# A change to a kernel

A Trainium2 kernel in raw Bass. Each change is traced through the code before it is run; then its result is given, and at the end why.

## The inputs

From the reference program:

~~~python
D_MODEL = 1024
BATCH = 1
SEQ = 1024
DEPTH = 1
CHUNK = 64
PLE_DIM = 256
EPS = 1e-6
LRU_WIDTH = D_MODEL // 2
LRU_BLOCKS = 8
LRU_BLOCK = LRU_WIDTH // LRU_BLOCKS
CONV_WIDTH = 4
LRU_C = 8.0
N_Q_HEADS = 8
N_KV_HEADS = 2
HEAD_DIM = 64
Q_GROUP = N_Q_HEADS // N_KV_HEADS
WINDOW = 128
WINDOW_CHUNKS = WINDOW // CHUNK
ATTN_WIDTH = N_Q_HEADS * HEAD_DIM
KV_WIDTH = N_KV_HEADS * HEAD_DIM
MIX_WIDTH = LRU_WIDTH + ATTN_WIDTH
IN_WIDTH = 2 * LRU_WIDTH + ATTN_WIDTH + 2 * KV_WIDTH
D_FF = 4 * D_MODEL
NEG_INF = -1e30
kernel_name = "hymba_rglru_swa_sink_alibi_block"
_drawn_inputs = setup_inputs
def setup_inputs(seed: int = 0) -> dict:
    key = jax.random.key(seed)
    ks = jax.random.split(key, 24)
    f32 = jnp.float32
    def nrm(k, shape, scale):
        return jax.random.normal(k, shape, f32) * scale
    def gain(k, shape):
        return 1.0 + 0.05 * jax.random.normal(k, shape, f32)
    a0 = jax.random.uniform(ks[10], (DEPTH, LRU_WIDTH), f32, 0.9, 0.999)
    base = a0 ** (1.0 / LRU_C)
    lam = jnp.log(base) - jnp.log1p(-base)
    return {
        "x": nrm(ks[0], (BATCH, SEQ, D_MODEL), 1.0),
        "p": nrm(ks[1], (DEPTH, BATCH, SEQ, PLE_DIM), 1.0),
        "g_mix": gain(ks[2], (DEPTH, D_MODEL)),
        "w_in": nrm(ks[3], (DEPTH, D_MODEL, IN_WIDTH), D_MODEL ** -0.5),
        "w_conv": nrm(ks[4], (DEPTH, CONV_WIDTH, LRU_WIDTH), CONV_WIDTH ** -0.5),
        "b_conv": nrm(ks[5], (DEPTH, LRU_WIDTH), 0.02),
        "w_lru_a": nrm(ks[6], (DEPTH, LRU_BLOCKS, LRU_BLOCK, LRU_BLOCK), LRU_BLOCK ** -0.5),
        "b_lru_a": nrm(ks[7], (DEPTH, LRU_WIDTH), 0.02),
        "w_lru_i": nrm(ks[8], (DEPTH, LRU_BLOCKS, LRU_BLOCK, LRU_BLOCK), LRU_BLOCK ** -0.5),
        "b_lru_i": nrm(ks[9], (DEPTH, LRU_WIDTH), 0.02),
        "lru_lambda": lam,
        "sinks": nrm(ks[11], (DEPTH, N_Q_HEADS), 0.5),
        "g_lru_out": gain(ks[12], (DEPTH, LRU_WIDTH)),
        "g_attn_out": gain(ks[13], (DEPTH, ATTN_WIDTH)),
        "w_out": nrm(ks[14], (DEPTH, MIX_WIDTH, D_MODEL), MIX_WIDTH ** -0.5),
        "g_ffn": gain(ks[15], (DEPTH, D_MODEL)),
        "w_ff1": nrm(ks[16], (DEPTH, D_MODEL, D_FF), D_MODEL ** -0.5),
        "w_ff2": nrm(ks[17], (DEPTH, D_FF, D_MODEL), D_FF ** -0.5),
        "g_ple": gain(ks[18], (DEPTH, D_MODEL)),
        "w_ple_gate": nrm(ks[19], (DEPTH, D_MODEL, D_MODEL), D_MODEL ** -0.5),
        "w_ple_proj": nrm(ks[20], (DEPTH, PLE_DIM, D_MODEL), PLE_DIM ** -0.5),
        "g_final": gain(ks[21], (D_MODEL,)),
    }
def setup_inputs(seed=0):
    import zlib
    import numpy as np
    out = dict(_drawn_inputs(seed))
    spreads = {}
    factors = {'b_lru_a': 21.369, 'b_lru_i': 8.0, 'g_ple': 25.929}
    for name, (base, spread) in spreads.items():
        noise = np.random.default_rng([zlib.crc32(name.encode()), seed]).standard_normal(out[name].shape)
        drawn = base * np.exp(spread * noise) if base else spread * noise
        out[name] = __import__('jax').numpy.asarray(drawn.astype(out[name].dtype))
    for name, factor in factors.items():
        out[name] = (out[name] * factor).astype(out[name].dtype)
    return out
~~~

## The kernel

This version passes the check below. Parts that the changes do not touch are left out, as marked.

~~~python
from contextlib import ExitStack
import numpy as np
import concourse.bass as bass
from concourse import mybir
F32 = mybir.dt.float32
F32R = mybir.dt.float32r
ALU = mybir.AluOpType
ACT = mybir.ActivationFunctionType
AX = mybir.AxisListType
P = 128
SEQ = 1024
D = 1024
KD = D // P
HALF = SEQ // 2
LRU = D // 2
LT = LRU // P
ATT = D // 2
HD = 64
# ... lines 19 to 22 left out
FF = 4 * D
# ... lines 24 to 27 left out
PAD = CHUNK
PIECE = 2048
HP = PIECE // 2
QP = HP // 2
STAGES = 4
IN_PIECES = IN_W // 256
OUT_PIECES = 4
FF_BLOCK = 256
FF_BLOCKS = FF // FF_BLOCK
GATE_PIECES = D // 256
# ... lines 38 to 44 stand in the diff
L0 = IN_GROUPS
A0 = L0 + L_GROUPS
MAIN_GROUPS = A0 + A_GROUPS
IN_BANKS = 4
# ... lines 49 to 51 left out
H_MIX, H_LRU, H_ATT, H_PLE = 0, 16, 24, 32
SS_MIX, SS_LRU, SS_ATT, SS_FFN, SS_PLE, SS_FIN = 0, 2, 4, 6, 8, 10
SQ_TILES = [8, 8, 4, 4, 4, 4, 8, 8, 8, 8] + [KD] * len(PARTS)
SQ_BY = [sum(SQ_TILES[:n + 1]) for n in range(len(SQ_TILES))]
RING = 2
POOL_OUT, DVE_OUT = (6, 7), (0, 1, 2, 3, 4, 5)
OUT_AT = {14: ((0, 0), (1, 0)), 15: ((2, 0), (3, 0)), 16: ((4, 0),), 17: ((5, 0),), 18: ((6, 0),), 19: ((7, 0),),
# ... lines 59 to 64 stand in the diff
                  ("g_final", KD), ("sinks", 8)):
    VEC[_name] = slice(sum(v.stop - v.start for v in VEC.values()), sum(v.stop - v.start for v in VEC.values()) + _n)
NVEC = sum(v.stop - v.start for v in VEC.values())
def build(nc, x, p, vectors, gates_w, w_in, w_out, w_ff1, w_ff2, w_ple_gate, w_ple_proj, alibi, out):
    ctx = ExitStack()
    with ctx:
        KB = 1024
        base = -(-(nc.sbuf_base) // 32) * 32
        def at(name, offset, shape, dt=F32):
            return nc.alloc_sbuf_tensor_at(name, shape, dt, offset=base + offset)
        def sem(name):
            return ctx.enter_context(nc.semaphore(name))
        XT, HH, HL, WH, WL, ST = 0, 32 * KB, 64 * KB, 96 * KB, 112 * KB, 128 * KB
        T, Y, G, Q = 144 * KB, 160 * KB, 176 * KB, 192 * KB
        KV = 208 * KB
        xT = at("xT", XT, [P, KD, SEQ])
        h_hi = at("h_hi", HH, [P, KD, SEQ], F32R)
        h_lo = at("h_lo", HL, [P, KD, SEQ], F32R)
        w_hi = at("w_hi", WH, [P, 2, PIECE], F32R)
        w_lo = at("w_lo", WL, [P, 2, PIECE], F32R)
        stage = at("stage", ST, [P, STAGES, HP])
# ... lines 86 to 103 left out
        prob = at("prob", G, [P, 2, 1024])
        probT = at("probT", G + 8 * KB, [P, 1024])
        bias = at("bias", G + 12 * KB, [P, 512])
        r_ffn = at("r_ffn", KV, [P, SEQ])
        raw = ((at("raw00", G, [P, LT, HALF]), at("raw01", T, [P, LT, HALF])),
               (at("raw10", T + 8 * KB, [P, LT, HALF]), at("raw11", Q, [P, LT, HALF])))
# ... lines 110 to 115 stand in the diff
        pw_hi = at("pw_hi", Q, [P, PIECE], F32R)
        pw_lo = at("pw_lo", Q + 8 * KB, [P, PIECE], F32R)
        pw_raw = at("pw_raw", Q + 8 * KB, [P, PIECE])
        kept = at("kept", Y, [P, KD, HALF])
        gt = at("gt", G, [P, 2, HALF])
        r_fin = at("r_fin", KV, [P, SEQ])
        sq2 = at("sq2", G + 4 * KB, [P, RING, HALF])
        acc2 = at("acc2", KV + 4 * (PAD + SEQ), [P, SEQ])
# ... lines 124 to 133 left out
        relu = at("relu", KV + 2 * 4 * (PAD + SEQ), [P, 2, HALF])
        nsink, eps, lam = (small[n] for n in ("nsink", "eps", "lam"))
        nmax, smax, esink, den = (small[n] for n in ("nmax", "smax", "esink", "den"))
        (v_mix, v_conv, v_bconv, v_ba, v_bi, v_lam, v_lru, v_att, v_ffn, v_ple, v_fin, sink) = (
            vec[:, VEC[n]] for n in VEC)
        c_tanh, c_exp = lam[:, 4, :], lam[:, 5, :]
        bank = [ctx.enter_context(nc.psum_tensor(f"bank{i}", [P, HALF], F32)) for i in range(8)]
        x_in = [sem(f"x_in{i}") for i in range(8)]
        stage_in = [sem(f"stage_in{i}") for i in range(STAGES)]
        gw_high, gw_split, gx_high, gx_low = (sem(n) for n in ("gw_high", "gw_split", "gx_high", "gx_low"))
        vec_in, gatew_in, bias_in, p_in = sem("vec_in"), sem("gatew_in"), sem("bias_in"), sem("p_in")
        pw_in, pw_high, pw_ready, pp_kept = sem("pw_in"), sem("pw_high"), sem("pw_ready"), sem("pp_kept")
        first_w_in, first_x_in, last_done = sem("first_w_in"), sem("first_x_in"), sem("last_done")
        first_high, first_low = sem("first_high"), sem("first_low")
        out_ready = [sem(f"out_ready{k}") for k in range(KD)]
        out_done = [sem(f"out_done{pair}") for pair in range(KD // 2)]
        consts, w_split, sq_used, p_ready, pool_chain = (
            sem(n) for n in ("consts", "w_split", "sq_used", "p_ready", "pool_chain"))
        main_done, gates_done, ss_done, vt_done, s_done, pt_done, o_done, ff1_done, ff2_done, gate_done, ple_done = (
            sem(n) for n in ("main_done", "gates_done", "ss_done", "vt_done", "s_done", "pt_done", "o_done",
                             "ff1_done", "ff2_done", "gate_done", "ple_done"))
        w_high, h_high, sq_done, rms_done, lam_exp, gates_sig, lru_tanh, lru_exp, lru_root = (
            sem(n) for n in ("w_high", "h_high", "sq_done", "rms_done", "lam_exp", "gates_sig", "lru_tanh",
                             "lru_exp", "lru_root"))
        gelu_done, vt_read, exp_done, pt0_read, u_high, pp_high, gate_sig, x_scaled = (
            sem(n) for n in ("gelu_done", "vt_read", "exp_done", "pt0_read", "u_high", "pp_high", "gate_sig",
                             "x_scaled"))
        dve_chain, lam_abs, lam_ready, h_ready, main_free, conv_done, lru_m2, state_done = (
            sem(n) for n in ("dve_chain", "lam_abs", "lam_ready", "h_ready", "main_free", "conv_done", "lru_m2",
                             "state_done"))
        y_done, y_normed, s_read, max_done, den_done, pt1_read, o_read, pads_ready = (
            sem(n) for n in ("y_done", "y_normed", "s_read", "max_done", "den_done", "pt1_read", "o_read",
# ... lines 166 to 176 stand in the diff
            return qT[:, hf * 8:(hf + 1) * 8, j, :]
        def lx(j):
            return lane[:, j + 1, :]
# ... lines 180 to 199 left out
        def piece_free(eng, n):
            if n < IN_PIECES:
                eng.wait_ge(main_done, 4 * (n + 1))
            elif n < IN_PIECES + 2:
                eng.wait_ge(main_done, L0 + 8 * (n - IN_PIECES + 1))
            else:
                eng.wait_ge(main_done, A0 + 12 + 4 * (n - IN_PIECES - 2))
# ... lines 207 to 212 left out
        def result(k, part):
            first, width = PARTS[part]
            return o_ring[:, k, first % HALF:first % HALF + width]
        def add_square(eng, n, i, ring, total):
            q = SQ_BY[n] - SQ_TILES[n] + i
            if n >= 2 and i == 0:
                eng.wait_ge(ss_done, n - 1)
            eng.wait_ge(sq_done, q + 1)
            if q >= 1:
                eng.wait_ge(sq_used, q)
            dst, src = total[:, span(n)[0]], ring_tile(ring, q)
            if i == 0:
                eng.tensor_copy(dst, src).then_inc(sq_used, 1)
            else:
                eng.tensor_tensor(dst, dst, src, ALU.add).then_inc(sq_used, 1)
        block = ctx.enter_context(nc.Block())
        @block.sync
        def _(sp):
# ... lines 231 to 234 left out
            def load_half(s, src):
                if s >= STAGES:
                    sp.wait_ge(w_split, s - STAGES + 1)
                sp.dma_start(stage[:, s % STAGES, :], src).then_inc(stage_in[s % STAGES], 16)
            def load_piece(n, w, i):
                for h in range(2):
                    load_half(2 * n + h, w[i, h])
            sp.dma_start(stage[:, 0, 0:QP], w_in[0, 0, :, 0:QP]).then_inc(first_w_in, 16)
            sp.dma_start(vec[:, :], vectors).then_inc(vec_in, 16)
            sp.dma_start(xT[:, 0, half(0)], x[0:P, half(0)]).then_inc(first_x_in, 16)
            sp.dma_start(stage[:, 0, QP:HP], w_in[0, 0, :, QP:HP]).then_inc(stage_in[0], 16)
            sp.dma_start(xT[:, 1, half(0)], x[P:2 * P, half(0)]).then_inc(x_in[0], 16)
# ... lines 247 to 251 left out
            for n in range(1, IN_PIECES):
                load_piece(n, w_in, n)
                if n == 1:
                    sp.dma_start(gate_w[:, :, :, :], gates_w).then_inc(gatew_in, 16)
            load_piece(IN_PIECES, w_out, 0)
            sp.wait_ge(y_normed, LT)
# ... lines 258 to 269 stand in the diff
            for part in range(LAST):
                for pair in range(KD // 2):
                    k = 2 * pair
                    sp.wait_ge(out_ready[k], part + 1)
                    sp.wait_ge(out_ready[k + 1], part + 1)
                    sp.dma_start(out_tiles[:, k:k + 2, tokens(part)], result(slice(k, k + 2), part)
                                 ).then_inc(out_done[pair], 16)
            for run in LAST_STORES:
                for k in range(run.start, run.stop):
                    sp.wait_ge(out_ready[k], LAST + 1)
                sp.dma_start(out_tiles[:, run, tokens(LAST)], result(run, LAST)).then_inc(last_done, 16)
            for pair in range(KD // 2):
                sp.wait_ge(out_done[pair], 16 * LAST)
            sp.wait_ge(last_done, 16 * len(LAST_STORES))
        @block.gpsimd
        def _(pool):
# ... lines 286 to 291 left out
            def low(s):
                n = s // 2
                pool.wait_ge(w_high, s + 1)
                o = (s % 2) * HP
                lo, hi = w_lo[:, slot(n), o:o + HP], w_hi[:, slot(n), o:o + HP]
                pool.tensor_tensor(lo, stage[:, s % STAGES, :], hi, ALU.subtract).then_inc(w_split, 1)
            def sums(n, ring, total):
                for i in range(SQ_TILES[n]):
                    add_square(pool, n, i, ring, total)
# ... lines 301 to 345 left out
            def ffn_low(k, hf):
                pool.wait_ge(ffn_high, KD * hf + k + 1)
                pool.tensor_tensor(h_lo[:, k, half(hf)], raw_h(k, hf), h_hi[:, k, half(hf)], ALU.subtract
                                   ).then_inc(ffn_ready, 1)
            for k in range(4):
                ffn_low(k, 0)
            low(2 * FF_FIRST)
# ... lines 353 to 367 stand in the diff
            sums(SS_PLE + 1, sq2, acc2)
            for q in range(len(PARTS) * KD):
                if q >= 2:
                    add_square(pool, SS_FIN + (q - 2) // KD, (q - 2) % KD, sq2, acc2)
                if q % 2 == 1 and q // 2 + 2 < GATE_PIECES * len(PARTS):
                    low(2 * (GATE_FIRST + 2 + q // 2))
# ... lines 374 to 377 left out
            for k in POOL_OUT:
                pool.wait_ge(out_done[k // 2], 16)
                pool.tensor_tensor(result(k, LAST), xT[:, k, tokens(LAST)], r_fin[:, tokens(LAST)], ALU.mult
# ... lines 381 to 390 stand in the diff
                o = o[:, :]
                if before is not None:
                    pe.wait_ge(main_free, before + 1)
                for k in range(kt):
                    if ready and k == 0:
                        pe.wait_ge(w_split, 2 * n + 1)
                    if ready and k == kt // 2:
                        pe.wait_ge(w_split, 2 * n + 2)
                    if h_first is not None:
                        pe.wait_ge(h_ready, h_first + k + 1)
# ... lines 401 to 404 left out
                    hh, hl = h_hi[:, k_h + k, half(hf)], h_lo[:, k_h + k, half(hf)]
                    last = passes(o, sl[0], sl[1], hh, hl, k == 0, k == kt - 1)
                last.then_inc(main_done, 1)
            def first_groups(hf):
                g = 2 * hf
                for k in range(KD):
                    if hf == 0 and k == 0:
                        pe.wait_ge(first_low, 1)
                    if hf == 0 and k in (2, 4):
                        pe.wait_ge(w_split, k // 2)
                    pe.wait_ge(h_ready, H_MIX + 8 * hf + k + 1)
                    for m in range(2):
                        c = k * 256 + m * P
                        last = passes(bank[g + m][:, :], w_hi[:, 0, c:c + P], w_lo[:, 0, c:c + P],
# ... lines 419 to 467 left out
            def turn_p(u):
                pe.wait_ge(p_ready, u + 1)
                for g in range(NKV):
# ... lines 471 to 474 left out
                    for i in range(4):
                        last = pe.transpose(bank[6 + g][:, i * P:(i + 1) * P],
                                            prob[:, u % 2, (4 * g + i) * P:(4 * g + i + 1) * P], ident[:, :])
                    last.then_inc(pt_done, 1)
            def values(u):
# ... lines 480 to 485 left out
                for cp in range(2):
                    v, c = v_win(2 * u + cp)
                    for g in range(NKV):
                        last = pe.matmul(bank[3][g * HD:(g + 1) * HD, cp * 256:(cp + 1) * 256],
# ... lines 490 to 524 left out
            for g in range(A_GROUPS):
# ... lines 526 to 528 left out
                group(A0 + g, IN_PIECES + 2 + n, LT, m, hf, LT, H_ATT + 4 * hf if n == 0 and m == 0 else None,
                      hf == 0 and m == 0)
                if g == 1:
                    sum_rows(SS_ATT + 1, acc, 5)
# ... lines 533 to 551 stand in the diff
                        q = KD * hf + m
                        o = bank[4 + q % 4][:, :]
                        pe.wait_ge(y_added, 16 * b + (q + 1))
                        for k in range(2):
                            c = k * D + m * P
                            hh, hl = u_hi[:, k, half(hf)], u_lo[:, k, half(hf)]
                            last = passes(o, w_hi[:, n2, c:c + P], w_lo[:, n2, c:c + P], hh, hl, k == 0, k == 1)
                        last.then_inc(ff2_done, 1)
            pe.sem_inc(relu_done, 4)
            pe.sem_inc(y_added, 4)
            pe.wait_ge(rms_done, SS_ATT + 2)
            pe.wait_ge(w_split, 2 * (FF_FIRST + 1))
            for hf in range(2):
                for m in range(2):
                    pe.wait_ge(relu_done, 2 * hf + m + 1)
                pe.wait_ge(main_free, A0 + (15, 16)[hf])
                for k, m in ([(k, m) for m in range(2) for k in range(KD)] if hf == 0 else
# ... lines 569 to 575 stand in the diff
                        last.then_inc(ff1_done, 1)
# ... lines 577 to 589 stand in the diff
                if q >= 2:
                    pe.wait_ge(gate_scaled, q - 1)
                else:
                    pe.wait_ge(pp_kept, 4 + q + 1)
                for k in range(KD):
                    if m == 0 and k % 4 == 0:
                        pe.wait_ge(w_split, 2 * n + 1 + k // 4)
                    if i == 0 and m == 0 and part < 2:
                        pe.wait_ge(h_ready, H_PLE + KD * part + k + 1)
                    c = k * 256 + m * P
                    last = passes(bank[q % 2][:, 0:width], w_hi[:, slot(n), c:c + P], w_lo[:, slot(n), c:c + P],
                                  h_hi[:, k, tok], h_lo[:, k, tok], k == 0, k == KD - 1)
                last.then_inc(gate_done, 1)
            def project(part, m):
                q, tok, width = KD * part + m, tokens(part), PARTS[part][1]
                if q == 0:
                    pe.wait_ge(pw_ready, 2)
# ... lines 607 to 618 left out
                for k in range(2):
                    c = k * D + m * P
                    last = passes(o[:, 0:width], pw_hi[:, c:c + P], pw_lo[:, c:c + P],
# ... lines 622 to 645 left out
        def _(act):
            def high(s):
                n = s // 2
                act.wait_ge(stage_in[s % STAGES], stage_count(s))
                o = (s % 2) * HP
                hi = w_hi[:, slot(n), o:o + HP]
                act.activation(hi, stage[:, s % STAGES, :], ACT.Copy).then_inc(w_high, 1)
            def stage_count(s):
                return 16 * (s // STAGES + 1)
# ... lines 655 to 799 left out
            def ffn_split(k, hf):
                act.wait_ge(ffn_normed, KD * hf + k + 1)
                act.activation(h_hi[:, k, half(hf)], raw_h(k, hf), ACT.Copy).then_inc(ffn_high, 1)
            def ffn_square(k, hf):
                act.wait_ge(main_free, A0 + 8 * hf + k + 1)
                square(SQ_BY[SS_FFN + hf] - 8 + k, sq, xT[:, k, half(hf)])
# ... lines 806 to 817 stand in the diff
            for k in range(4):
                ffn_split(k, 0)
                if k % 2 == 1:
                    ffn_square(2 + k // 2, 1)
            piece_free(act, 9)
            high(2 * FF_FIRST)
            high(2 * FF_FIRST + 1)
            for k in range(4, KD):
                ffn_split(k, 0)
                if k == 5:
# ... lines 828 to 862 stand in the diff
                square(SQ_BY[SS_PLE + hf] - 8 + k, sq2, xT[:, k, half(hf)])
            def keep(m):
                act.wait_ge(ple_done, m + 1)
                act.activation(kept[:, m, :], bank[m % 4][:, :], ACT.Copy).then_inc(pp_kept, 1)
            def gate_high(n):
# ... lines 868 to 873 stand in the diff
            act.wait_ge(ff2_done, 16 * FF_BLOCKS)
            gate_high(GATE_FIRST + 1)
            for k in range(6):
# ... lines 877 to 888 left out
            def final_scale(k):
                act.wait_ge(sq_done, SQ_BY[SS_FIN + LAST - 1] + k + 1)
                x_k = xT[:, k, tokens(LAST)]
                act.activation(x_k, x_k, ACT.Copy, scale=v_fin[:, k:k + 1]).then_inc(x_scaled, 1)
# ... lines 893 to 910 left out
        def _(dve):
# ... lines 912 to 916 left out
            def split_low(i, src, scale, k, hf):
                dve.wait_ge(h_high, i + 1)
                o, hi = h_lo[:, k, half(hf)], h_hi[:, k, half(hf)]
                if H_ATT <= i < H_PLE:
                    o, hi = by_chunk(o), by_chunk(hi)
                if scale is None:
                    dve.tensor_tensor(o, src, hi, ALU.subtract).then_inc(h_ready, 1)
                else:
                    dve.scalar_tensor_tensor(out=o, in0=src, scalar=scale, in1=hi, op0=ALU.mult,
                                             op1=ALU.subtract).then_inc(h_ready, 1)
# ... lines 927 to 1134 left out
            def ffn_norm(k, hf):
                dve.scalar_tensor_tensor(out=raw_h(k, hf), in0=xT[:, k, half(hf)], scalar=v_ffn[:, k:k + 1],
                                         in1=r_ffn[:, half(hf)], op0=ALU.mult, op1=ALU.mult).then_inc(ffn_normed, 1)
# ... lines 1138 to 1154 left out
            for g in range(13, A_GROUPS):
                add_a(g)
                add_square(dve, SS_FFN + 1, g - 8, sq, acc)
            invert(SS_FFN + 1, r_ffn)
            for k in range(KD):
                ffn_norm(k, 1)
# ... lines 1161 to 1211 stand in the diff
            def gate_scale(q):
                part, width = q // KD, PARTS[q // KD][1]
                dve.wait_ge(gate_done, q + 1)
# ... lines 1215 to 1218 left out
            def gate_add(q):
# ... lines 1220 to 1228 left out
                dve.tensor_tensor(g, projected, g, ALU.mult).then_inc(x_gated, 1)
                dve.wait_ge(x_gated, 2 * q + 1)
                dve.tensor_tensor(x_q, x_q, g, ALU.add).then_inc(x_gated, 1)
# ... lines 1232 to 1259 left out
def kernel(**inputs):
# ... lines 1261 to 1263 left out
    def pieces(w, kt):
        rows, cols = w.shape
        c = PIECE // kt
        w = w.reshape(rows // (kt * P), 2, kt // 2, P, cols // c, c)
        return np.ascontiguousarray(w.transpose(0, 4, 1, 3, 2, 5).reshape(-1, 2, P, HP))
# ... lines 1269 to 1283 left out
    arrays = {
        "x": np.ascontiguousarray(f["x"][0].T),
        "p": np.ascontiguousarray(f["p"][0, 0].T),
        "vectors": np.ascontiguousarray(np.concatenate([columns[n] for n in VEC], axis=1)),
# ... lines 1288 to 1294 stand in the diff
    }
    head = (4 * np.arange(2)[None, :, None] + 2 * np.arange(2)[None, None, :]
            + np.repeat(np.arange(2), HD)[:, None, None])
    dist = np.abs(CHUNK + np.tile(np.arange(CHUNK), 2)[:, None] - np.arange(2 * CHUNK)[None, :])
    arrays["alibi"] = (-(2.0 ** -(head + 1.0))[:, :, :, None] * dist[:, None, None, :]).reshape(P, 512).astype(
# ... lines 1300 to 1307 left out
~~~

## The check

Each version is built for the chip and then run in the instruction-level simulator with its race detector on. The run must end, and the outputs must be finite and agree with the reference within bounds. A version can fail by a data race, a semaphore race, a deadlock, NaN or inf, wrong values, a read of memory that it has not written, or a refusal by the build. The simulator fills memory that was never written with NaN and refuses most reads of bytes that still belong to an earlier tile. The race detector takes semaphore waits and drains, with what follows from them, as order. Queue order serves between TensorE's matmuls and transposes, except in the row-tile case below; on another engine it does not order a compute instruction's write after an earlier compute instruction's read, whatever the distance. It also counts as data races, when nothing orders them, two engines on one PSUM bank and 32-partition quadrant, reads included; two matmuls from different row tiles of one tiling mode into one bank and quadrant; and two Pool instructions in which different Q7 cores both read or both write the same 16 partitions, the cores being counted from each operand's start partition. A wait on an engine's compute instruction covers its earlier compute instructions. Most reads of SBUF or PSUM bytes last written under another tensor's name are refused, padding included.

## Change 1, to the kernel above

~~~diff
--- before.py
+++ after.py
@@ -38,7 +38,7 @@
 PARTS = ((0, HALF), (HALF, HALF // 2), (HALF + HALF // 2, HALF // 2))
 LAST = len(PARTS) - 1
 FF_FIRST = IN_PIECES + OUT_PIECES
-GATE_FIRST = FF_FIRST + 2 * FF_BLOCKS
+GATE_FIRST = FF_FIRST + 2
 IN_GROUPS = 4 * IN_PIECES
 L_GROUPS = 16
 A_GROUPS = 16
@@ -59,6 +59,8 @@
           21: ((0, 1), (1, 1)), 22: ((2, 1),), 23: ((3, 1), (4, 1), (5, 1), (6, 1), (7, 1))}
 LAST_STORES = (slice(0, 1), slice(1, 3), slice(6, 8), slice(3, 5), slice(5, 6))
 RING_FREE = 2
+QUAD = 4 * P
+PRODUCTS = 7
 VEC = {}
 for _name, _n in (("g_mix", KD), ("w_conv", 4 * LT), ("b_conv", LT), ("b_lru_a", LT), ("b_lru_i", LT),
                   ("lru_lambda", LT), ("g_lru_out", LT), ("g_attn_out", LT), ("g_ffn", KD), ("g_ple", KD),
@@ -110,6 +112,17 @@
         u_hi = at("u_hi", Y, [P, 2, SEQ], F32R)
         u_lo = at("u_lo", Y + 8 * KB, [P, 2, SEQ], F32R)
         usq = at("usq", KV + 4 * (PAD + SEQ), [P, 2, HALF])
+        h_raw = at("h_raw", HL, [P, KD, SEQ])
+        w_raw = at("w_raw", WL, [P, 2, PIECE])
+        s_hi = at("s_hi", ST, [P, 3, QUAD], F32R)
+        s_lo = at("s_lo", ST + 6 * KB, [P, 3, QUAD], F32R)
+        s_raw = at("s_raw", ST + 6 * KB, [P, 3, QUAD])
+        t_hi = {1: at("t1_hi", G + 8 * KB, [P, LT, HALF], F32R), 2: at("t2_hi", T, [P, LT, HALF], F32R),
+                3: h_hi[:, 0:LT, 0:HALF], 4: at("t4_hi", Q + 8 * KB, [P, LT, HALF], F32R)}
+        t_lo = {1: at("t1_lo", G, [P, LT, HALF], F32R), 2: at("t2_lo", T + 8 * KB, [P, LT, HALF], F32R),
+                3: h_lo[:, 0:LT, 0:HALF], 4: at("t4_lo", Q, [P, LT, HALF], F32R)}
+        t_raw = {1: raw[0][0], 2: raw[1][0], 3: h_raw[:, 0:LT, 0:HALF], 4: raw[1][1]}
+        late = at("late", KV, [P, 2, HALF])
         pT = at("pT", G + 8 * KB, [P, 2, SEQ])
         pT_hi = at("pT_hi", T, [P, 2, SEQ], F32R)
         pT_lo = at("pT_lo", T + 8 * KB, [P, 2, SEQ], F32R)
@@ -166,11 +179,26 @@
                              "pads_ready"))
         att_normed, ffn_normed, ffn_high, ffn_ready = (
             sem(n) for n in ("att_normed", "ffn_normed", "ffn_high", "ffn_ready"))
+        w1_in, w1_high, w1_split, s_made, w2_in, w2_high, w2_split, prod_done = (
+            sem(n) for n in ("w1_in", "w1_high", "w1_split", "s_made", "w2_in", "w2_high", "w2_split", "prod_done"))
+        p1_read, p5_read, u2_made, u3_made, c22_made, c12_made, c11_read, c21_made = (
+            sem(n) for n in ("p1_read", "p5_read", "u2_made", "u3_made", "c22_made", "c12_made", "c11_read",
+                             "c21_made"))
+        t_made, t_high, t_ready = ({i: sem(f"{n}{i}") for i in (1, 2, 3, 4)} for n in ("t_made", "t_high", "t_ready"))
         relu_done, u_sq, u_ready, y_added, pp_ready, gate_scaled, x_gated, fin_ready = (
             sem(n) for n in ("relu_done", "u_sq", "u_ready", "y_added", "pp_ready", "gate_scaled", "x_gated",
                              "fin_ready"))
         def half(hf):
             return slice(hf * HALF, (hf + 1) * HALF)
+        def w1_quarter(ring, q):
+            return ring[:, FF_FIRST % 2, q * QUAD:(q + 1) * QUAD]
+        def w1_column(k, m):
+            return (2 * (k // LT) + m) * QUAD + (k % LT) * P
+        def left(i, w, c):
+            return (w1_quarter(w, 0), c[:, 1, :], c[:, 0, :], w1_quarter(w, 1), c[:, 2, :], w1_quarter(w, 2),
+                    w1_quarter(w, 3))[i]
+        def right(i, h, t):
+            return (h[:, 0:LT, half(1)], t[2], t[1], t[3], h[:, LT:KD, half(0)], h[:, LT:KD, half(1)], t[4])[i]
         def raw_h(k, hf):
             return raw[k // LT][hf][:, k % LT, :]
         def q_tile(j, hf):
@@ -258,12 +286,26 @@
             sp.dma_start(bias[:, :], alibi).then_inc(bias_in, 16)
             for i in range(1, OUT_PIECES):
                 load_piece(IN_PIECES + i, w_out, i)
-            with sp.Fori(0, FF_BLOCKS) as b:
-                for i in range(4):
-                    s0 = 2 * FF_FIRST + i
-                    sp.wait_ge(w_split, 4 * b + (s0 - STAGES + 1))
-                    sp.dma_start(stage[:, s0 % STAGES, :], (w_ff1 if i < 2 else w_ff2)[b, i % 2]
-                                 ).then_inc(stage_in[s0 % STAGES], 16)
+            load_piece(FF_FIRST, w_ff1, 0)
+            load_piece(FF_FIRST + 1, w_ff2, 0)
+            def load_w1(b):
+                for h in range(2):
+                    sp.dma_start(w_raw[:, FF_FIRST % 2, h * HP:(h + 1) * HP], w_ff1[b, h]).then_inc(w1_in, 16)
+            def load_w2(b):
+                sp.wait_ge(ff2_done, 16 * b)
+                for h in range(2):
+                    sp.dma_start(w_raw[:, (FF_FIRST + 1) % 2, h * HP:(h + 1) * HP], w_ff2[b, h]).then_inc(w2_in, 16)
+            sp.wait_ge(ff1_done, 4)
+            load_w1(1)
+            load_w2(1)
+            with sp.Fori(2, FF_BLOCKS) as b:
+                sp.wait_ge(prod_done, PRODUCTS * b - PRODUCTS)
+                load_w1(b)
+                load_w2(b)
+            sp.wait_ge(prod_done, PRODUCTS * (FF_BLOCKS - 1))
+            sp.dma_start(pT[:, :, :], p.rearrange("(k q) t -> q k t", q=P)).then_inc(p_in, 16)
+            for h in range(2):
+                sp.dma_start(pw_raw[:, h * HP:(h + 1) * HP], w_ple_proj[0, h]).then_inc(pw_in, 16)
             for i in range(GATE_PIECES * len(PARTS)):
                 load_piece(GATE_FIRST + i, w_ple_gate, i % GATE_PIECES)
             out_tiles = out.rearrange("(k p) t -> p k t", p=P)
@@ -353,15 +395,52 @@
             low(2 * FF_FIRST + 1)
             for k in range(4, KD):
                 ffn_low(k, 0)
+            low(2 * FF_FIRST + 2)
+            low(2 * FF_FIRST + 3)
             for k in range(KD):
                 ffn_low(k, 1)
-            with pool.Fori(0, FF_BLOCKS) as b:
-                for i in range(4):
-                    s0 = 2 * FF_FIRST + 2 + i
-                    n0, o = s0 // 2, (s0 % 2) * HP
-                    pool.wait_ge(w_high, 4 * b + (s0 + 1))
-                    pool.tensor_tensor(w_lo[:, n0 % 2, o:o + HP], stage[:, s0 % STAGES, :],
-                                       w_hi[:, n0 % 2, o:o + HP], ALU.subtract).then_inc(w_split, 1)
+            def t_low(i):
+                for k in range(LT):
+                    pool.wait_ge(t_high[i], k + 1)
+                    pool.tensor_tensor(t_lo[i][:, k, :], t_raw[i][:, k, :], t_hi[i][:, k, :], ALU.subtract
+                                       ).then_inc(t_ready[i], 1)
+            def w1_low(b):
+                done = 4 * b - 4
+                a11, a21, a12, a22 = (w1_quarter(w_raw, q) for q in range(4))
+                s1, s2, s4 = (s_raw[:, i, :] for i in range(3))
+                pool.wait_ge(w1_in, 32 * b)
+                pool.tensor_tensor(s1, a21, a22, ALU.add).then_inc(s_made, 1)
+                pool.wait_ge(s_made, done + 1)
+                pool.tensor_tensor(s2, s1, a11, ALU.subtract).then_inc(s_made, 1)
+                pool.tensor_tensor(a21, a11, a21, ALU.subtract).then_inc(s_made, 1)
+                pool.wait_ge(s_made, done + 3)
+                pool.tensor_tensor(s4, a12, s2, ALU.subtract).then_inc(s_made, 1)
+                pool.wait_ge(s_made, done + 4)
+                for i in range(PRODUCTS):
+                    pool.wait_ge(w1_high, PRODUCTS * b + (i + 1 - PRODUCTS))
+                    pool.tensor_tensor(left(i, w_lo, s_lo), left(i, w_raw, s_raw), left(i, w_hi, s_hi), ALU.subtract
+                                       ).then_inc(w1_split, 1)
+            def w2_low(b):
+                for h in range(2):
+                    o = slice(h * HP, (h + 1) * HP)
+                    pool.wait_ge(w2_high, 2 * b + (h - 1))
+                    pool.tensor_tensor(w_lo[:, (FF_FIRST + 1) % 2, o], w_raw[:, (FF_FIRST + 1) % 2, o],
+                                       w_hi[:, (FF_FIRST + 1) % 2, o], ALU.subtract).then_inc(w2_split, 1)
+            t_low(3)
+            w1_low(1)
+            t_low(4)
+            w2_low(1)
+            w1_low(2)
+            with pool.Fori(2, FF_BLOCKS - 1) as b:
+                w2_low(b)
+                w1_low(b + 1)
+            w2_low(FF_BLOCKS - 1)
+            for h in range(2):
+                o = slice(h * HP, (h + 1) * HP)
+                pool.wait_ge(pw_high, h + 1)
+                pool.tensor_tensor(pw_lo[:, o], pw_raw[:, o], pw_hi[:, o], ALU.subtract).then_inc(pw_ready, 1)
+            low(2 * GATE_FIRST)
+            low(2 * GATE_FIRST + 1)
             sums(SS_PLE, sq2, acc2)
             low(2 * (GATE_FIRST + 1))
             low(2 * (GATE_FIRST + 1) + 1)
@@ -381,10 +460,10 @@
                                    ).then_inc(out_ready[k], 1)
         @block.tensor
         def _(pe):
-            def passes(o, whi, wlo, hh, hl, first, last):
-                pe.matmul(o, whi, hh, start=first, stop=False)
-                pe.matmul(o, whi, hl, start=False, stop=False)
-                return pe.matmul(o, wlo, hh, start=False, stop=last)
+            def passes(o, whi, wlo, hh, hl, first, last, onto=False):
+                pe.matmul(o, whi, hh, start=first, stop=False, skip_group_check=onto)
+                pe.matmul(o, whi, hl, start=False, stop=False, skip_group_check=onto)
+                return pe.matmul(o, wlo, hh, start=False, stop=last, skip_group_check=onto)
             def group(g, n, kt, m, hf, k_h, h_first, ready, middle=None):
                 cols = PIECE // kt
                 o, before = main_bank(g)
@@ -533,19 +612,23 @@
                 if g == 8:
                     sum_rows(SS_FFN, acc, 7)
             n1, n2 = FF_FIRST % 2, (FF_FIRST + 1) % 2
-            def ff1(b, hf, m):
-                j = 2 * hf + m
-                if j == 0:
-                    pe.wait_ge(w_split, 4 * b + 2 * (FF_FIRST + 1))
-                pe.wait_ge(relu_done, 4 * b + (j + 1))
-                for k in range(KD):
-                    c = k * 256 + m * P
-                    hh, hl = h_hi[:, k, half(hf)], h_lo[:, k, half(hf)]
-                    last = passes(bank[j][:, :], w_hi[:, n1, c:c + P], w_lo[:, n1, c:c + P], hh, hl,
-                                  k == 0, k == KD - 1)
-                last.then_inc(ff1_done, 1)
+            def product(b, i):
+                o = bank[(0, 1, 3, 2, 3, 0, 2)[i]][:, :]
+                if i == 4:
+                    pe.wait_ge(p5_read, b)
+                if i == 5:
+                    pe.wait_ge(p1_read, b)
+                if i == 6:
+                    pe.wait_ge(u3_made, b)
+                pe.wait_ge(w1_split, PRODUCTS * b + (i + 1 - PRODUCTS))
+                whi, wlo = left(i, w_hi, s_hi), left(i, w_lo, s_lo)
+                hh, hl = right(i, h_hi, t_hi), right(i, h_lo, t_lo)
+                for k in range(LT):
+                    c = slice(k * P, (k + 1) * P)
+                    last = passes(o, whi[:, c], wlo[:, c], hh[:, k, :], hl[:, k, :], i < 4 and k == 0, k == LT - 1,
+                                  i >= 4)
+                last.then_inc(prod_done, 1)
             def ff2(b):
-                pe.wait_ge(w_split, 4 * b + 2 * (FF_FIRST + 2))
                 for hf in range(2):
                     pe.wait_ge(u_ready, 4 * b + (2 * hf + 2 + RING_FREE))
                     for m in range(KD):
@@ -569,7 +652,7 @@
                              [(k, m) for k in range(KD) for m in range(2)]):
                     if m == 0:
                         pe.wait_ge(ffn_ready, KD * hf + k + 1)
-                    c = k * 256 + m * P
+                    c = w1_column(k, m)
                     last = passes(bank[2 * hf + m][:, :], w_hi[:, n1, c:c + P], w_lo[:, n1, c:c + P],
                                   h_hi[:, k, half(hf)], h_lo[:, k, half(hf)], k == 0, k == KD - 1)
                     if k == KD - 1:
@@ -577,13 +660,26 @@
                     if hf == 0 and m == 0 and k == 5:
                         sum_rows(SS_FFN + 1, acc, 7)
             pe.wait_ge(rms_done, SS_FFN + 2)
+            pe.wait_ge(w_split, 2 * (FF_FIRST + 2))
             ff2(0)
-            with pe.Fori(1, FF_BLOCKS) as b:
-                for hf in range(2):
-                    for m in range(2):
-                        ff1(b, hf, m)
+            pe.wait_ge(relu_done, 4 + 4)
+            for i in range(PRODUCTS):
+                if i in (1, 2, 3, 6):
+                    pe.wait_ge(t_ready[(0, 2, 1, 3, 0, 0, 4)[i]], LT)
+                product(1, i)
+            pe.wait_ge(w2_split, 2)
+            ff2(1)
+            with pe.Fori(2, FF_BLOCKS) as b:
+                for i in range(PRODUCTS):
+                    if i < 4:
+                        pe.wait_ge((c11_read, u2_made, c12_made, c21_made)[i], b - 1)
+                    product(b, i)
+                pe.wait_ge(w2_split, 2 * b)
                 ff2(b)
-            pe.wait_ge(relu_done, 4 + 4 * FF_BLOCKS)
+            pe.wait_ge(c11_read, FF_BLOCKS - 1)
+            pe.wait_ge(u2_made, FF_BLOCKS - 1)
+            pe.wait_ge(c12_made, FF_BLOCKS - 1)
+            pe.wait_ge(c21_made, FF_BLOCKS - 1)
             def gate(part, i, m):
                 n = GATE_FIRST + i + GATE_PIECES * part
                 q, tok, width = KD * part + 2 * i + m, tokens(part), PARTS[part][1]
@@ -806,12 +902,8 @@
             for k in range(2):
                 ffn_square(k, 0)
             att_high(1)
-            act.dma_start(pT[:, :, :], p.rearrange("(k q) t -> q k t", q=P)).then_inc(p_in, 16)
             for k in range(2, KD):
                 ffn_square(k, 0)
-            act.wait_ge(h_ready, H_PLE)
-            for h in range(2):
-                act.dma_start(pw_raw[:, h * HP:(h + 1) * HP], w_ple_proj[0, h]).then_inc(pw_in, 16)
             ffn_square(0, 1)
             root(SS_FFN, 7, r_ffn, D)
             ffn_square(1, 1)
@@ -828,35 +920,71 @@
                     ffn_square(4, 1)
             for k in range(5, KD):
                 ffn_square(k, 1)
+            piece_free(act, 10)
+            high(2 * FF_FIRST + 2)
+            high(2 * FF_FIRST + 3)
             root(SS_FFN + 1, 7, r_ffn, D)
             for k in range(KD):
                 ffn_split(k, 1)
-            def ff_high(b, i):
-                s0 = 2 * FF_FIRST + 2 + i
-                n0, o = s0 // 2, (s0 % 2) * HP
-                act.wait_ge(stage_in[s0 % STAGES], 16 * b + stage_count(s0))
-                act.activation(w_hi[:, n0 % 2, o:o + HP], stage[:, s0 % STAGES, :], ACT.Copy).then_inc(w_high, 1)
+            def rectify(j):
+                act.wait_ge(ff1_done, j + 1)
+                if j >= 2:
+                    act.wait_ge(u_sq, RING_FREE + j - 1)
+                act.activation(relu[:, j % 2, :], bank[j][:, :], ACT.Relu).then_inc(relu_done, 1)
+                act.wait_ge(relu_done, 4 + j + 1)
+                act.activation(u_hi[:, j % 2, half(j // 2)], relu[:, j % 2, :], ACT.Square).then_inc(u_high, 1)
+            def t_high_part(i):
+                for k in range(LT):
+                    act.wait_ge(t_made[i], k + 1)
+                    if i == 2:
+                        act.wait_ge(ffn_ready, KD + k + 1)
+                    act.activation(t_hi[i][:, k, :], t_raw[i][:, k, :], ACT.Copy).then_inc(t_high[i], 1)
+            def w1_high_part(b, i):
+                if i in (1, 2, 3, 4):
+                    act.wait_ge(s_made, 4 * b + ((0, 2, 1, 3, 4)[i] - 4))
+                else:
+                    act.wait_ge(w1_in, 32 * b)
+                act.activation(left(i, w_hi, s_hi), left(i, w_raw, s_raw), ACT.Copy).then_inc(w1_high, 1)
+            def hidden_high(b, i, src):
+                act.wait_ge(u_sq, 4 * b + (RING_FREE + i + 1))
+                act.activation(u_hi[:, (1, 0, 0, 1)[i], half((0, 0, 1, 1)[i])], src, ACT.Copy).then_inc(u_high, 1)
             def ff_block(b):
-                act.wait_ge(y_added, 16 * b + 4)
-                ff_high(b, 0)
-                ff_high(b, 1)
-                for j in range(4):
-                    hf, m = j // 2, j % 2
-                    act.wait_ge(relu_done, 4 * b + (4 + j + 1))
-                    act.activation(u_hi[:, m, half(hf)], relu[:, j % 2, :], ACT.Square).then_inc(u_high, 1)
-                ff_high(b, 2)
-                ff_high(b, 3)
-            ff_block(0)
-            act.wait_ge(p_in, 16)
-            for i in range(4):
-                k, hf = i % 2, i // 2
-                act.activation(pT_hi[:, k, half(hf)], pT[:, k, half(hf)], ACT.Copy).then_inc(pp_high, 1)
-            act.wait_ge(pw_in, 32)
-            for h in range(2):
-                o = slice(h * HP, (h + 1) * HP)
-                act.activation(pw_hi[:, o], pw_raw[:, o], ACT.Copy).then_inc(pw_high, 1)
-            with act.Fori(1, FF_BLOCKS) as b:
+                done = PRODUCTS * b - PRODUCTS
+                act.wait_ge(prod_done, done + 1)
+                act.wait_ge(u_ready, 4 * b + RING_FREE)
+                act.activation(relu[:, 0, :], bank[0][:, :], ACT.Copy).then_inc(p1_read, 1)
+                act.wait_ge(prod_done, done + 3)
+                act.activation(relu[:, 1, :], bank[3][:, :], ACT.Copy).then_inc(p5_read, 1)
+                act.wait_ge(w2_in, 32 * b)
+                for h in range(2):
+                    o = slice(h * HP, (h + 1) * HP)
+                    act.activation(w_hi[:, (FF_FIRST + 1) % 2, o], w_raw[:, (FF_FIRST + 1) % 2, o], ACT.Copy
+                                   ).then_inc(w2_high, 1)
+                hidden_high(b, 0, relu[:, 1, :])
+                hidden_high(b, 1, usq[:, 1, :])
+                act.wait_ge(prod_done, done + 6)
+                act.activation(late[:, 0, :], bank[0][:, :], ACT.Relu).then_inc(c11_read, 1)
+                hidden_high(b, 2, late[:, 0, :])
+                hidden_high(b, 3, late[:, 1, :])
+            rectify(0)
+            rectify(1)
+            t_high_part(3)
+            rectify(2)
+            rectify(3)
+            t_high_part(1)
+            w1_high_part(1, 0)
+            t_high_part(2)
+            for i in range(1, PRODUCTS):
+                w1_high_part(1, i)
+            t_high_part(4)
+            ff_block(1)
+            for i in range(PRODUCTS):
+                w1_high_part(2, i)
+            with act.Fori(2, FF_BLOCKS - 1) as b:
                 ff_block(b)
+                for i in range(PRODUCTS):
+                    w1_high_part(b + 1, i)
+            ff_block(FF_BLOCKS - 1)
             def ple_high(k, hf):
                 act.wait_ge(y_added, 4 + 16 * (FF_BLOCKS - 1) + KD * hf + k + 1)
                 split_high(H_PLE + KD * hf + k, xT[:, k, half(hf)], v_ple[:, k:k + 1], k, hf)
@@ -868,6 +996,18 @@
                 high(2 * n)
                 high(2 * n + 1)
             for k in range(KD):
+                if k == 2:
+                    act.wait_ge(p_in, 16)
+                    for i in range(4):
+                        act.activation(pT_hi[:, i % 2, half(i // 2)], pT[:, i % 2, half(i // 2)], ACT.Copy
+                                       ).then_inc(pp_high, 1)
+                if k == 4:
+                    act.wait_ge(pw_in, 32)
+                    for h in range(2):
+                        o = slice(h * HP, (h + 1) * HP)
+                        act.activation(pw_hi[:, o], pw_raw[:, o], ACT.Copy).then_inc(pw_high, 1)
+                if k == 6:
+                    gate_high(GATE_FIRST)
                 ple_high(k, 0)
             keep(0)
             keep(1)
@@ -1161,51 +1301,120 @@
             dve.sem_inc(u_sq, RING_FREE)
             dve.sem_inc(u_ready, RING_FREE)
             dve.sem_inc(u_high, RING_FREE)
-            def hidden(b, j):
-                hf, m = j // 2, j % 2
-                dve.wait_ge(ff1_done, 4 * b + (j + 1))
-                dve.wait_ge(u_high, 4 * b + (j - 1 + RING_FREE))
-                dve.wait_ge(u_sq, 4 * b + (j - 1 + RING_FREE))
-                dve.tensor_scalar(relu[:, j % 2, :], bank[j][:, :], 0.0, None, ALU.max).then_inc(relu_done, 1)
-                dve.wait_ge(relu_done, 4 * b + (4 + j + 1))
-                dve.wait_ge(u_ready, 4 * b + (j - 1 + RING_FREE))
-                dve.tensor_tensor(usq[:, j % 2, :], relu[:, j % 2, :], relu[:, j % 2, :], ALU.mult
-                                  ).then_inc(u_sq, 1)
-                dve.wait_ge(u_sq, 4 * b + (RING_FREE + j + 1))
-                dve.wait_ge(u_high, 4 * b + (RING_FREE + j + 1))
-                dve.tensor_tensor(u_lo[:, m, half(hf)], usq[:, j % 2, :], u_hi[:, m, half(hf)],
+            def hidden_square(j):
+                dve.wait_ge(relu_done, 4 + j + 1)
+                if j >= 2:
+                    dve.wait_ge(u_ready, RING_FREE + j - 1)
+                dve.tensor_tensor(usq[:, j % 2, :], relu[:, j % 2, :], relu[:, j % 2, :], ALU.mult).then_inc(u_sq, 1)
+            def hidden_low(j):
+                dve.wait_ge(u_sq, RING_FREE + j + 1)
+                dve.wait_ge(u_high, RING_FREE + j + 1)
+                dve.tensor_tensor(u_lo[:, j % 2, half(j // 2)], usq[:, j % 2, :], u_hi[:, j % 2, half(j // 2)],
                                   ALU.subtract).then_inc(u_ready, 1)
+            def t_make(i, k):
+                n11, n12, n21, n22 = (raw[0][1][:, k, :], raw[0][0][:, k, :], raw[1][1][:, k, :], raw[1][0][:, k, :])
+                if i == 3:
+                    dve.wait_ge(ff1_done, 2)
+                    dve.wait_ge(ffn_normed, LT + k + 1)
+                    ins = dve.tensor_tensor(t_raw[3][:, k, :], n22, n12, ALU.subtract)
+                elif i == 1:
+                    dve.wait_ge(ffn_ready, k + 1)
+                    dve.wait_ge(ffn_normed, KD + k + 1)
+                    ins = dve.tensor_tensor(t_raw[1][:, k, :], n12, n11, ALU.subtract)
+                elif i == 2:
+                    dve.wait_ge(ffn_ready, LT + k + 1)
+                    dve.wait_ge(t_made[1], k + 1)
+                    ins = dve.tensor_tensor(t_raw[2][:, k, :], n22, t_raw[1][:, k, :], ALU.subtract)
+                else:
+                    dve.wait_ge(ffn_ready, KD + LT + k + 1)
+                    dve.wait_ge(t_made[2], k + 1)
+                    ins = dve.tensor_tensor(t_raw[4][:, k, :], n21, t_raw[2][:, k, :], ALU.subtract)
+                ins.then_inc(t_made[i], 1)
+            def t_low(i, k):
+                dve.wait_ge(t_high[i], k + 1)
+                dve.tensor_tensor(t_lo[i][:, k, :], t_raw[i][:, k, :], t_hi[i][:, k, :], ALU.subtract
+                                  ).then_inc(t_ready[i], 1)
+            def square_up(c):
+                return dve.scalar_tensor_tensor(out=c, in0=c, scalar=0.0, in1=c, op0=ALU.max, op1=ALU.mult
+                                                ).then_inc(u_sq, 1)
+            def strassen_low(b, i, src):
+                dve.wait_ge(u_high, 4 * b + (RING_FREE + i + 1))
+                m, hf = (1, 0, 0, 1)[i], (0, 0, 1, 1)[i]
+                dve.tensor_tensor(u_lo[:, m, half(hf)], src, u_hi[:, m, half(hf)], ALU.subtract
+                                  ).then_inc(u_ready, 1)
+            def hidden(b):
+                done = PRODUCTS * b - PRODUCTS
+                u2, c22, u3, c12, c11, c21 = (relu[:, 0, :], relu[:, 1, :], usq[:, 0, :], usq[:, 1, :],
+                                              late[:, 0, :], late[:, 1, :])
+                dve.wait_ge(prod_done, done + 2)
+                dve.wait_ge(p1_read, b)
+                dve.tensor_tensor(u2, bank[1][:, :], u2, ALU.add).then_inc(u2_made, 1)
+                dve.wait_ge(prod_done, done + 4)
+                dve.wait_ge(u2_made, b)
+                dve.tensor_tensor(u3, bank[2][:, :], u2, ALU.add).then_inc(u3_made, 1)
+                dve.wait_ge(u3_made, b)
+                dve.wait_ge(p5_read, b)
+                dve.tensor_tensor(c22, c22, u3, ALU.add).then_inc(c22_made, 1)
+                dve.wait_ge(c22_made, b)
+                square_up(c22)
+                dve.wait_ge(prod_done, done + 5)
+                dve.tensor_tensor(c12, bank[3][:, :], u2, ALU.add).then_inc(c12_made, 1)
+                strassen_low(b, 0, c22)
+                dve.wait_ge(c12_made, b)
+                square_up(c12)
+                strassen_low(b, 1, c12)
+                dve.wait_ge(c11_read, b)
+                square_up(c11)
+                dve.wait_ge(prod_done, done + 7)
+                dve.tensor_tensor(c21, bank[2][:, :], u2, ALU.add).then_inc(c21_made, 1)
+                strassen_low(b, 2, c11)
+                dve.wait_ge(c21_made, b)
+                square_up(c21)
+                strassen_low(b, 3, c21)
             def add_ff(b, q):
                 hf, m = q // KD, q % KD
                 dve.wait_ge(ff2_done, 16 * b + (q + 1))
                 dst = xT[:, m, half(hf)]
                 dve.tensor_tensor(dst, bank[4 + q % 4][:, :], dst, ALU.add).then_inc(y_added, 1)
-            for j in range(4):
-                hidden(0, j)
+            for j in range(2):
+                hidden_square(j)
+            for j in range(2):
+                hidden_low(j)
+            for k in range(LT):
+                t_make(3, k)
+            for k in range(LT):
+                t_make(1, k)
+            for j in range(2, 4):
+                hidden_square(j)
+            for j in range(2, 4):
+                hidden_low(j)
             for q in range(16):
+                k = q % LT
+                if q < 4:
+                    t_make(2, k)
+                elif q < 8:
+                    t_make(4, k)
+                elif q < 12:
+                    t_low(2, k)
+                else:
+                    t_low(1, k)
                 add_ff(0, q)
+            with dve.Fori(1, FF_BLOCKS - 1) as b:
+                hidden(b)
+                for q in range(16):
+                    add_ff(b, q)
+            hidden(FF_BLOCKS - 1)
+            for q in range(16):
+                add_ff(FF_BLOCKS - 1, q)
+                if q >= KD:
+                    k = q - KD
+                    split_low(H_PLE + k, xT[:, k, half(0)], v_ple[:, k:k + 1], k, 0)
                 if q >= 12:
                     i = q - 12
                     k, hf = i % 2, i // 2
                     dve.wait_ge(pp_high, i + 1)
                     dve.tensor_tensor(pT_lo[:, k, half(hf)], pT[:, k, half(hf)], pT_hi[:, k, half(hf)],
                                       ALU.subtract).then_inc(pp_ready, 1)
-            for h in range(2):
-                o = slice(h * HP, (h + 1) * HP)
-                dve.wait_ge(pw_high, h + 1)
-                dve.tensor_tensor(pw_lo[:, o], pw_raw[:, o], pw_hi[:, o], ALU.subtract).then_inc(pw_ready, 1)
-            with dve.Fori(1, FF_BLOCKS - 1) as b:
-                for j in range(4):
-                    hidden(b, j)
-                for q in range(16):
-                    add_ff(b, q)
-            for j in range(4):
-                hidden(FF_BLOCKS - 1, j)
-            for q in range(16):
-                add_ff(FF_BLOCKS - 1, q)
-                if q >= KD:
-                    k = q - KD
-                    split_low(H_PLE + k, xT[:, k, half(0)], v_ple[:, k:k + 1], k, 0)
             for i in range(6):
                 split_low(H_PLE + KD + i, xT[:, i, half(1)], v_ple[:, i:i + 1], i, 1)
             invert(SS_PLE, r_mix)
@@ -1288,7 +1497,8 @@
         "gates_w": gates_w,
         "w_in": pieces(w_in, KD),
         "w_out": pieces(w_out, LT),
-        "w_ff1": pieces(f["w_ff1"][0], KD),
+        "w_ff1": np.ascontiguousarray(f["w_ff1"][0].reshape(2, LT, P, FF_BLOCKS, 2, P).transpose(3, 0, 2, 4, 1, 5)
+                                      ).reshape(FF_BLOCKS, 2, P, HP),
         "w_ff2": pieces(f["w_ff2"][0], 2),
         "w_ple_gate": pieces(f["w_ple_gate"][0], KD),
         "w_ple_proj": pieces(f["w_ple_proj"][0], 2),
~~~

### Trace

**1. The diff in order.**
- `GATE_FIRST` becomes FF_FIRST + 2, so the stage, `w_high` and `w_split` counts skip FF blocks 1 to 15. `QUAD` = 512 and `PRODUCTS` = 7 are added.
- New names: `h_raw` on HL, `w_raw` on WL, `s_hi`/`s_lo`/`s_raw` on ST (12 KB of 16), `t_hi`/`t_lo`/`t_raw` over G, T, Q and part of h, and `late` on KV.
- New semaphores, and the helpers `left`, `right`, `w1_column`.
- sync: FF weights from block 1 go straight into `w_raw`; p and the projection load after all products.
- gpsimd: low parts of t3, t4, the sums, w1, w2 and pw.
- tensor: seven products on banks 0 to 3 replace `ff1`.
- scalar: `rectify`, high parts, PSUM copies. The p and pw loads and splits move.
- vector: `t_make`, `t_low`, `hidden(b)`, and moved splits.
- host: `w_ff1` is laid out in quarters.

**2. Algebra.** Quarter index is 2*(K half)+m, so a11, a21, a12, a22 = quarters 0, 1, 2, 3. With s1=a21+a22, s2=s1-a11, s3=a11-a21, s4=a12-s2 and t1=n12-n11, t2=n22-t1, t3=n22-n12, t4=n21-t2, the products are a11·n11 (bank 0), s2·t2 (1), s1·t1 (3), s3·t3 (2), s4·n22 (3), a12·n21 (0), a22·t4 (2). Then u2 = bank0+bank1, u3 = u2+bank2, c22 = u3+P5, c12 = u2+bank3, c11 = bank0, c21 = u2+bank2. The sign of t4 is reversed from the usual form and c21 adds, so the result is right. `n11` is half 1, so c11 is (m 0, half 1), matching index 2 of `(1, 0, 0, 1)` and `(0, 0, 1, 1)`.

**3. Host layout.** The reshape gives (Khalf, kt, p, b, m, c); the transpose gives (b, Khalf, p, m, kt, c). The column is m*512+kt*128+c within half h, which equals `w1_column`.

**4. PSUM.** Do the second products accumulate? `i < 4 and k == 0` sets start only for the first four; products 4, 5, 6 add on banks 3, 0, 2. The Trainium skill's PSUM page lets a synchronised read sit in the middle of a group. Reads are closed by `p5_read`, `p1_read`, `u3_made` at b. For b = 2 the starts wait for `c11_read`, `u2_made`, `c12_made`, `c21_made` at 1, in the order of banks 0, 1, 3, 2. Block 1 waits `relu_done` 8, after all four rectify reads. Banks hold.

**5. Weights.** `load_w1(2)` waits `prod_done` 7; `load_w1(1)` waits `ff1_done` 4. `w1_in` reaches 32b only when both halves have landed. Could Pool overwrite `w_raw` quarter 0 before its own s2 and s3 read it? `pool.wait_ge(s_made, done + 4)` covers those. Scalar reads each part before Pool's in-place low through `w1_high` 7b+i-6. `load_w2(b)` waits `ff2_done` 16b, and the scalar write of `w_hi` waits `w2_in` 32b.

**6. ST reuse.** Pool writes `s_raw` after `low(2 * FF_FIRST + 3)` reads stage. `w1_in` needs `ff1_done` 4, for which PE waited `ffn_ready` up to 16; Pool's `ffn_low(k, 1)` follow those lows, so they are covered.

**7. Relu ring in block 0.** `rectify(2)` writes relu slot 0, read by scalar's own Square of j=0 and by vector's square. The earlier `act.wait_ge(relu_done, 4 + j + 1)` at j=1 waits for an instruction after Square 0, covering it. `u_sq` ≥ 3 covers vector's square 0. For j=3, the wait at j=2 covers Square 1, and `u_sq` ≥ 4 the vector side.

**8. t3.** `t_raw[3]` overlays `h_lo` k 0..3, half 0. `ff1_done` 2 means PE finished half 0, and later products take half 0 only for k 4..7. Inputs: `ffn_normed` LT+k+1 covers raw10 and raw00.

**9. t1, in place.** `t_raw[1]` is `raw[0][0]`, the same bytes as n12. Who reads raw00[k] before this write?
- Scalar's split and Pool's `ffn_low(k, 0)`: closed by `dve.wait_ge(ffn_ready, k + 1)`.
- `t_make(3, k)` on vector: `dve.tensor_tensor(t_raw[3][:, k, :], n22, n12, ALU.subtract)` reads n12 = raw00[k].

The stream is t_make(3,0), (3,1), (3,2), (3,3), then t_make(1,0), with nothing between. The waits of t_make(1,0) are `ffn_ready` ≥ 1 and `ffn_normed` ≥ 9. The first counts Pool's half-0 lows. The second counts vector's own `ffn_norm(0, 1)`, issued before any t_make. Neither depends on t_make(3,0). The increment of `t_made[3]` by t_make(3,0) is waited on by scalar, but no line brings that back to vector before t_make(1,0).

**10. Is another order available?** Could `ffn_ready` be met only after t3 work? Pool's `t_low(3)` comes after all its `ffn_low` and increments `t_ready[3]`, not `ffn_ready`. For k=3, `ffn_ready` 4 and `ffn_normed` 12 are equally old. The distance of four instructions does not serve: the check gives a vector write no queue order after an earlier read. So the read of raw00[k] by t_make(3,k) and the write by t_make(1,k) are unordered for k=0; for k=1..3 no later wait adds anything.

**11. Siblings.** t_make(2,k) writes raw10[k], also read by t_make(3,k), but waits `t_made[1]` ≥ k+1, a later vector instruction, which covers it. t_make(4,k) waits `t_made[2]`. `t2_hi` over raw01 waits `t_made[2]` and `ffn_ready` KD+k+1. Only t1 lacks such a wait.

**12. Steady loop.** In scalar's `ff_block(b)`, P1 enters relu slot 0 after `u_ready` 4b+2, i.e. every low of b-1; in `hidden(b)`, c12's write of usq slot 1 follows vector's wait on `u2_made` b, covering the old reads. No fault.

**13. Progress.** t_high_part(3) needs `ff1_done` 2 and hidden_low(1), both ahead of it. t_high_part(2) needs t_make(2) in vector's q 0..3, served by ff2(0). t_high_part(4) needs w1_low(1), which comes after t_low(3). The gate stage starts after `prod_done` 105; its lows follow w2_low(15). No cycle appears.

**14. Weighing.** Algebra, banks, weights and progress hold. The fault is the missing wait between t_make(3,k)'s read and t_make(1,k)'s in-place write of raw00. It depends on no data and is present on every schedule, and it falls before block 1. The values would probably still be right, but the race detector is expected to report it.

Verdict before the run: it fails with a data race (chance of passing: 8 in 100).

### Result

The version deadlocked.

~~~text
DeadlockException: Deadlock detected!
simulate(): machine quiescent with 33 timeline(s) still parked — deadlock:
  core 0 I-231: parked on SemWait { wait: SyncWait { sync_type: semaphore, id: 142, ant_name: Some("w_split"), wait_mode: sem_ge_imm, wait_value: Some(27), wait_reg: None }, receive_overhead_ns: 0 }
  core 0 I-3089: parked on SemWait { wait: SyncWait { sync_type: semaphore, id: 122, ant_name: Some("pw_ready"), wait_mode: sem_ge_imm, wait_value: Some(2), wait_reg: None }, receive_overhead_ns: 12 }
  core 0 I-4623: parked on SemWait { wait: SyncWait { sync_type: semaphore, id: 143, ant_name: Some("sq_used"), wait_mode: sem_ge_imm, wait_value: Some(49), wait_reg: None }, receive_overhead_ns: 8 }
[cut]
~~~

## Trying a fix

The list is cut. `w_split` 27 is sync's wait before half 30 (27 + `STAGES` - 1), which needs Pool's `low(2 * GATE_FIRST)`. `pw_ready` 2 is TensorE's in `project`. `sq_used` 49 is likely scalar's ring wait before square 50, k = 2 of SS_PLE. Pool can count it only in `sums(SS_PLE, sq2, acc2)`, behind its new `pool.wait_ge(pw_high, h + 1)` and `low` calls. Scalar supplies those at k == 4 and k == 6, after square 50: a cycle. Pool must sum first; that leaves scalar's order alone. Step 9's missing wait is a separate fault, and `t_low(2, k)` has its like: it overwrites raw10, which `t_make(4, k)` reads, while `ff2_done` 8 + k reaches back only to `add_ff(0, 3 + k)`. Waits on `t_made` close both.

~~~diff
--- before.py
+++ after.py
@@ -436,4 +436,5 @@
                 w1_low(b + 1)
             w2_low(FF_BLOCKS - 1)
+            sums(SS_PLE, sq2, acc2)
             for h in range(2):
                 o = slice(h * HP, (h + 1) * HP)
@@ -442,5 +443,4 @@
             low(2 * GATE_FIRST)
             low(2 * GATE_FIRST + 1)
-            sums(SS_PLE, sq2, acc2)
             low(2 * (GATE_FIRST + 1))
             low(2 * (GATE_FIRST + 1) + 1)
@@ -1321,4 +1321,5 @@
                     dve.wait_ge(ffn_ready, k + 1)
                     dve.wait_ge(ffn_normed, KD + k + 1)
+                    dve.wait_ge(t_made[3], k + 1)
                     ins = dve.tensor_tensor(t_raw[1][:, k, :], n12, n11, ALU.subtract)
                 elif i == 2:
@@ -1332,4 +1333,5 @@
                 ins.then_inc(t_made[i], 1)
             def t_low(i, k):
+                dve.wait_ge(t_made[4], k + 1)
                 dve.wait_ge(t_high[i], k + 1)
                 dve.tensor_tensor(t_lo[i][:, k, :], t_raw[i][:, k, :], t_hi[i][:, k, :], ALU.subtract
~~~

Pool now frees the square ring while scalar passes k = 4 and k = 6, so `pw_high` and `w_high` arrive, then `pw_ready` 2 and `w_split` 27. The first add needs only square 48, and no scalar step in that loop needs `pw_ready`. Both `t_made` waits count vector instructions issued earlier, so they cannot block. No count or address changes. The main risk is another race in the overlays or in left-out lines, hidden by the deadlock. Chance of passing: 77 in 100.

The patched version passed the check.

The run confirms that the wait cycle is gone; the patched version was not run on a chip. Moving `sums(SS_PLE, sq2, acc2)` cures it: Pool now makes the pw and first gate lows after those adds. The `t_made` waits add order that no run showed to be needed, so "a separate fault" is unproven. The ring wait was a guess at left-out `square`. "The first add needs only square 48" is false: it also waits for `ss_done` 7 and `sq_used` 48.

## Why change 1 failed

When the producer of a bounded ring waits for a slot, the drain that frees that slot must depend on nothing that the producer makes after that wait. This follows from the code's waits and each engine's in-order stream. Before the change, vector made the pw lows in block 0 and the first gate piece was split in the last FF block, both ahead of the SS_PLE squares. A chip would hang too (not run): the Trainium skill's page on debugging hangs lists unsatisfiable semaphore waits as a usual cause.

The trace in hindsight. Step 13 went wrong. It said "its lows follow w2_low(15)" and "No cycle appears" without laying Pool's tail beside scalar's `for k in range(KD)` loop. The printed `RING = 2`, `if k == 4:` and Pool's `sums` placed after the `pw_high` waits were the lines to compare. Step 14 repeats the error where it says that progress holds. Step 11 is also wrong in "Only t1 lacks such a wait": `t_low(2, k)` overwrites raw10[k], which `t_make(4, k)` reads, and no printed wait of the failing version orders the two.

The link in step 13 from t_high_part(4) to w1_low(1) is true: its `t_made[4]` comes from vector's `t_make(4, k)`, but in scalar's stream it stands behind the `w1_high_part(1, i)` calls, which wait for the sums of w1_low(1).

The verdict named a data race, and the run gave a deadlock. The read and write of steps 9 and 10 fall in block 0, well before the point where the engines parked, yet that run reported no race on them. No printed wait of the failing version orders the pair, and the printed lines do not explain the silence. The patched version adds such a wait, so its pass does not test whether the pair would have been reported.

To carry over. When work is moved into a loop that fills a small ring, write out producer and consumer side by side. Check that no drain the producer waits for needs, directly or through another engine, something that the producer makes only after that wait.
